# Feed-forward, pooling and state-space mixing, feed-forward layer with carried states

A Trainium2 kernel in Tile, and a series of changes to it. Each change is traced through the code, then its result is given.

The kernel runs a feed-forward block, a mixer with a windowed-pool branch and a chunked state-space branch, and a second feed-forward block over two token halves of 512 and 576 columns. Weights arrive by DMA through `load_w`, are split into a rounded part `wh` and a remainder `wl`, and each product is three matmul passes into a PSUM bank. PSUM tiles use the tags `pd` and `ps`; most SBUF tiles share the tag `act` with 61 slots. Side work such as norms, scan chunks and state stores is written as generators that `tick` steps between weight tiles. Tile derives the semaphores from each tile's reads and writes, and a slot passes on when its last reader has finished.

## The inputs

The reference program's inputs, by name, type and shape:

~~~text
x_prompt: float32 [1, 1024, 1024]
x_sample: float32 [8, 8, 1024]
state_pool: float32 [1, 8, 15, 1024]
state_conv: float32 [1, 8, 3, 3072]
state_ssm: float32 [1, 8, 32, 64, 128]
norm_ffn1: float32 [1, 1024]
ffn1_w_in: float32 [1, 1024, 5632]
ffn1_w_out: float32 [1, 2816, 1024]
norm_mix: float32 [1, 1024]
w_in: float32 [1, 1024, 8224]
pool_w_group: float32 [1, 4, 256, 256]
pool_scale: float32 [1, 1024]
pool_w_out: float32 [1, 1024, 1024]
conv_w: float32 [1, 4, 3072]
conv_b: float32 [1, 3072]
dt_bias: float32 [1, 32]
a_log: float32 [1, 32]
d_skip: float32 [1, 32]
ssd_norm: float32 [1, 2048]
ssd_w_out: float32 [1, 2048, 1024]
w_o: float32 [1, 1024, 1024]
norm_ffn2: float32 [1, 1024]
ffn2_w_in: float32 [1, 1024, 5632]
ffn2_w_out: float32 [1, 2816, 1024]
norm_final: float32 [1024]
~~~

## The kernel

This version passes the check below. Parts that the changes do not touch are left out, as marked.

~~~python
from contextlib import ExitStack
import concourse.bass as bass
import concourse.tile as tile
from concourse import mybir
from concourse.masks import make_identity
from concourse._compat import with_exitstack
F32 = mybir.dt.float32
F32R = mybir.dt.float32r
AF = mybir.ActivationFunctionType
ALU = mybir.AluOpType
P = 128
D = 1024
KD = D // P
FF = 2816
NFF = FF // P
SEQ = 1024
NB, NT = 8, 8
NS = NB * NT
EPS = 1e-6
HIST = 15
CH = 128
NH, NG, HPG, HD, DS = 32, 4, 8, 64, 128
CONVD = 3072
OFF_U, OFF_Z, OFF_X, OFF_B, OFF_C = 0, 1024, 3072, 5120, 5632
OFF_DT, OFF_G0, OFF_G1 = 6144, 6176, 7200
HALVES = (0, 1)
NTOK = (512, 576)
PIECES = (((0, 512),), ((0, 288), (288, 576)))
FF_BLOCKS = (3, 4, 4, 4, 4, 3)
N_ACT = 61
N_BIG = 3
N_W = 3
STEP = (6.5, 5.5)
STEP_S = 3.0
PACE = 2.5
X1_AT = 0.0
HP = 20
N_PD = 4
CONST_AT = 60.0
@with_exitstack
def tile_hybrid_pool_ssd_macaron(
    ctx: ExitStack,
    tc: tile.TileContext,
    x_prompt, x_sample, state_pool, state_conv, state_ssm,
    norm_ffn1, ffn1_w_in, ffn1_w_out, norm_mix, w_in, pool_w_group, pool_scale, pool_w_out,
    conv_w, conv_b, dt_bias, a_log, d_skip, ssd_norm, ssd_w_out, w_o,
    norm_ffn2, ffn2_w_in, ffn2_w_out, norm_final,
    c_tri, c_strict, c_tri_s, c_strict_s, c_bsel, c_invcnt,
    y_prompt, y_sample, new_pool_p, new_conv_p, new_ssm_p, new_pool_s, new_conv_s, new_ssm_s,
):
    nc = tc.nc
    V, S, T, G = nc.vector, nc.scalar, nc.tensor, nc.gpsimd
    dma = nc.sync.dma_start
    cp = ctx.enter_context(tc.tile_pool(name="const", bufs=1))
    sp = ctx.enter_context(tc.tile_pool(name="work", bufs=2))
    pp = ctx.enter_context(tc.tile_pool(name="psum", bufs=8, space=bass.MemoryType.PSUM))
    dp = ctx.enter_context(tc.tile_pool(name="dram", bufs=1, space=bass.MemoryType.DRAM))
    uid = [0]
    def nm(s):
        uid[0] += 1
        return f"{s}_{uid[0]}"
    def act(shape=(P, 576), dt=F32, name="a"):
        return sp.tile(list(shape), dt, tag="act", bufs=N_ACT, name=nm(name))
    def big(dt=F32, name="b"):
        return sp.tile([P, 4, 576], dt, tag="big", bufs=N_BIG, name=nm(name))
    def small(shape, name="s", bufs=2, dt=F32):
        return sp.tile(list(shape), dt, tag=name, bufs=bufs, name=nm(name))
    def psum(tag="ps", name="ps"):
        return pp.tile([P, 512], F32, tag=tag, bufs=N_PD if tag == "pd" else 8 - N_PD, name=nm(name))
    pe = [0.0]
    chains = []
    class Chain:
        def __init__(self, gen, delay):
            self.gen, self.due, self.done = gen, pe[0] + delay, False
        def step(self):
            try:
                self.due = pe[0] + (next(self.gen) or 0.0)
            except StopIteration:
                self.done = True
                chains.remove(self)
    def start(gen, delay=0.0):
        c = Chain(gen, delay)
        chains.append(c)
        return c
    def later(delay, fn):
        def g():
            fn()
            return
            yield
        return start(g(), delay)
    def finish(c):
        while not c.done:
            c.step()
    def tick():
        while chains:
            c = min(chains, key=lambda q: q.due)
            if c.due > pe[0]:
                return
            c.step()
    def mm(out, lhsT, rhs, start=True, stop=True):
        T.matmul(out, lhsT, rhs, start=start, stop=stop)
        pe[0] += max(out.free_size(), 64) / 2400.0 * (1 if rhs.dtype == F32R else 4)
    def tr(out, in_, idn):
        T.transpose(out, in_, idn)
        pe[0] += 0.107
    def const(shape, src, name):
        t = cp.tile(list(shape), F32, tag=name, name=name)
        nc.scalar.dma_start(t, src)
        return t
    ident = cp.tile([P, P], F32, tag="ident", name="ident")
    make_identity(nc, ident)
    ones = cp.tile([P, P], F32, tag="ones", name="ones")
    G.memset(ones, 1.0)
    rows = []
    def row_vec(src1d, n):
        rows.append((src1d, n))
        return sum(r[1] for r in rows[:-1])
# ... lines 118 to 128 left out
    cols = cp.tile([P, nr], F32, tag="cols", name="cols")
    def load_cols(lo_, hi_):
        rt = act((P, P), name="rows")
        at = 0
        for src, n in rows:
            if lo_ <= at < hi_:
                (dma if lo_ else nc.scalar.dma_start)(rt[at - lo_ : at - lo_ + n, :], src.rearrange("(k p) -> k p", p=P))
            at += n
        yield 8
        pt = psum("ps", "prow")
        tr(pt[:, : hi_ - lo_], rt[: hi_ - lo_, :], ident[: hi_ - lo_, : hi_ - lo_])
        V.tensor_copy(cols[:, lo_:hi_], pt[:, : hi_ - lo_])
    cwh = cp.tile([P, 5, 24], F32, tag="cwh", name="cwh")
    tri = cp.tile([P, P], F32, tag="tri", name="tri")
    strict = cp.tile([P, P], F32, tag="strict", name="strict")
    tri_s = cp.tile([NS, NS], F32, tag="tri_s", name="tri_s")
    strict_s = cp.tile([NS, NS], F32, tag="strict_s", name="strict_s")
    bsel = cp.tile([NS, NB], F32, tag="bsel", name="bsel")
    invcnt = cp.tile([P, 16], F32, tag="invcnt", name="invcnt")
    dtb = cp.tile([NH, 1], F32, tag="dtb", name="dtb")
    Abc = cp.tile([P, NH], F32, tag="Abc", name="Abc")
    Dcol = cp.tile([P, 16], F32, tag="Dcol", name="Dcol")
    xdtp = [cp.tile([P, 4, 2, P], F32, tag=f"xdtp{i}", name=f"xdtp{i}") for i in range(2)]
    xdt_n = [0]
    def load_consts():
# ... lines 154 to 167 left out
        V.tensor_scalar_mul(cwh[:, 4, :], cols[:, i_cb : i_cb + 24], 0.5)
        S.activation(Abc, Abc, AF.Exp)
        V.tensor_scalar_mul(Abc, Abc, -1.0)
    xspill = [[dp.tile([P, NTOK[h]], F32, tag=f"xs{h}_{m}", name=f"xspill{h}_{m}") for m in range(KD)] for h in HALVES]
    accd = [[dp.tile([P, NTOK[h]], F32, tag=f"ac{h}_{m}", name=f"accd{h}_{m}") for m in range(KD)] for h in HALVES]
    acs_d = [dp.tile([4, NH, CH], F32, tag=f"acsd{h}", name=f"acsd{h}") for h in HALVES]
    acs_sd = dp.tile([NH, NS], F32, tag="acssd", name="acssd")
    cd_sd = dp.tile([NH, NB], F32, tag="cdsd", name="cdsd")
    def load_w(w, k0, nk, c0, ncol=P):
        raw, wh, wl = (sp.tile([P, 4 * P], d, tag=t, bufs=N_W, name=nm(t))[:, : nk * ncol]
                       for t, d in (("wraw", F32), ("wh", F32R), ("wl", F32R)))
        dma(raw.rearrange("p (k c) -> p k c", c=ncol),
            w[k0 * P : (k0 + nk) * P, c0 : c0 + ncol].rearrange("(k p) c -> p k c", p=P))
        with tc.high_priority(HP):
            S.activation(wh, raw, AF.Copy)
            V.tensor_tensor(wl, raw, wh.bitcast(F32), op=ALU.subtract)
        return wh.rearrange("p (k c) -> p k c", c=ncol), wl.rearrange("p (k c) -> p k c", c=ncol)
    def products(out, Wh, Wl, kk, cs, xs, k, nk):
        for ps_, (W, lo_) in enumerate(((Wh, False), (Wh, True), (Wl, False))):
            for (h, fh, fl), pts in zip(xs, out):
                X = (fl if lo_ else fh)[k]
                for pt, (a, b) in zip(pts, PIECES[h]):
                    mm(pt[:, : b - a], W[:, kk, cs], X[:, a:b],
                       start=(k == 0 and ps_ == 0), stop=(k == nk - 1 and ps_ == 2))
    def banks(xs, tag, name):
        return [[psum(tag, name) for _ in PIECES[x[0]]] for x in xs]
    def dense(w, rk0, nk, c0, xs, tag="pd", name="pd"):
        out = banks(xs, tag, name)
        for kb in range(0, nk, 4):
            n4 = min(4, nk - kb)
            wh, wl = load_w(w, rk0 + kb, n4, c0)
            for kk in range(n4):
                products(out, wh, wl, kk, slice(0, P), xs, kb + kk, nk)
                tick()
        return out
    def dense2(w, rk0, c0, xs, tags=("pd", "pd"), name="pd"):
        wh, wl = load_w(w, rk0, 2, c0, 2 * P)
        for j in range(2):
            out = banks(xs, tags[j], name)
            for k in range(2):
                products(out, wh, wl, k, slice(j * P, (j + 1) * P), xs, k, 2)
            yield out
            tick()
    def split(src, hi, lo, scale=1.0):
        S.activation(hi, src, AF.Identity, scale=scale)
        if isinstance(scale, float) and scale == 1.0:
            V.tensor_tensor(lo, src, hi.bitcast(F32), op=ALU.subtract)
        else:
            V.scalar_tensor_tensor(lo, src, scale, hi.bitcast(F32), op0=ALU.mult, op1=ALU.subtract)
    def newton(ss, fr):
        r, t = fr
        S.activation(r, ss, AF.Sqrt)
        V.reciprocal(r, r)
        V.tensor_tensor(t, r, r, op=ALU.mult)
        V.tensor_tensor(t, t, ss, op=ALU.mult)
        V.tensor_scalar(t, t, -0.5, 1.5, op0=ALU.mult, op1=ALU.add)
        V.tensor_tensor(r, r, t, op=ALU.mult)
    def rstd(tiles, h, count, out, pace=1.0):
        N = NTOK[h]
        nch = 4 + h
        s = act((P, N), name="ssq")
        for i, x in enumerate(tiles):
            if i == 0:
                S.activation(s, x, AF.Square)
# ... lines 232 to 237 left out
        yield max(pace, 1.5)
        pt = psum("ps", "pss")
        for c in range(nch):
            n = P if c < 4 else NS
            mm(pt[:n, c : c + 1], s[:, c * P : c * P + n], ones[:, 0:1])
        sm = small((P, 3, 5), "rsm", 2)
# ... lines 244 to 247 left out
        if h == 1:
            V.tensor_scalar(sm[:NS, 2, 4:5], pt[:NS, 4:5], 1.0 / count, EPS, op0=ALU.mult, op1=ALU.add)
        newton(v, (sm[:, 0, :nch], sm[:, 1, :nch]))
        rb = act((P, 4, P), name="rb")
        rbs = small((NS, P), "rbs", 1) if h == 1 else None
        rbc = [rb[:, c, :] for c in range(4)] + [rbs]
        for c in range(nch):
            n = P if c < 4 else NS
            V.tensor_scalar_mul(rbc[c], ones[:n, :], sm[:n, 0, c : c + 1])
        yield 4.0
        r = act((P, N), name="r")
        for a, b in ((0, 4), (4, 5))[: 1 + h]:
            pt = psum("ps", "prb")
            for c in range(a, b):
                n = P if c < 4 else NS
                mm(pt[:, (c - a) * P : (c - a) * P + n], rbc[c], ident[:n, :n])
            S.copy(r[:, a * P : min(b * P, N)], pt[:, : min(b * P, N) - a * P])
        out.append(r)
        yield 1.5
    def norm_split(xt, h, gi, out, pace=1.0):
        N = NTOK[h]
# ... lines 269 to 271 left out
        for k in range(KD):
# ... lines 273 to 275 left out
            V.tensor_tensor(t, xt[k], rr[0], op=ALU.mult)
            split(t, a, b, cols[:, gi + k : gi + k + 1])
            hi.append(a)
            lo.append(b)
            yield pace
        out.append((h, hi, lo))
    def scaled(out, pts, h, r):
        for pt, (a, b) in zip(pts, PIECES[h]):
            V.tensor_tensor(out[:, a:b], pt[:, : b - a], r[:, a:b], op=ALU.mult)
    def func(out, pts, h, f, scale=1.0):
        for pt, (a, b) in zip(pts, PIECES[h]):
            S.activation(out[:, a:b], pt[:, : b - a], f, scale=scale)
    def h_tiles(nb):
        room = []
        for _ in range(N_BIG):
            t = big(F32R, "hb")
            room += [t[:, j, :] for j in range(4)]
        while len(room) < 4 * nb:
            room.append(act((P, 576), F32R, "hs"))
        out = []
        for h in HALVES:
            t = [[room.pop(0)[:, : NTOK[h]] for _ in range(nb)] for _ in range(2)]
            out.append((h, t[0], t[1]))
        return out
    def ffn(xt, xs, wi, wo, before, after, rs=None):
        blocks, b0 = [], 0
        for nb in FF_BLOCKS:
            blocks.append((b0, nb))
            b0 += nb
        for i, (b0, nb) in enumerate(blocks):
            hp = h_tiles(nb)
            for grp in ((0,), (1,)) if i == 0 else (HALVES,):
# ... lines 308 to 310 left out
                for j in range(nb):
                    ff = b0 + j
                    first = rs is not None and i == 0 and j == 0
                    pg = dense(wi, 0, KD, ff * P, gx, "pd", "pg")
                    if first:
                        pu = dense(wi, 0, KD, FF + ff * P, gx, "ps", "pu")
                    sg = []
                    for h, pts in zip(grp, pg):
                        g_ = act((P, NTOK[h]), name="g")
                        if rs:
# ... lines 321 to 325 left out
                    if not first:
                        pu = dense(wi, 0, KD, FF + ff * P, gx, "ps", "pu")
                    for h, pts, g_ in zip(grp, pu, sg):
                        if rs:
# ... lines 330 to 336 left out
            for grp in ((0,), (1,)) if last else (HALVES,):
                for m in range(KD):
                    po = dense(wo, b0, nb, m * P, [hp[h] for h in grp], ("pd", "ps")[m % 2], "po")
                    for h, pts in zip(grp, po):
                        x_ = xt[h][m]
# ... lines 342 to 348 left out
    def tok_rstd(src, n):
        ss = small((P, 4), "fss", 3)
        for q in range(2):
            junk = act((P, 512), name="junk")
            S.activation(junk[:n], src[q][:n], AF.Square, accum_out=ss[:n, q : q + 1])
        V.tensor_tensor(ss[:n, 2:3], ss[:n, 0:1], ss[:n, 1:2], op=ALU.add)
        V.tensor_scalar(ss[:n, 2:3], ss[:n, 2:3], 1.0 / D, EPS, op0=ALU.mult, op1=ALU.add)
        fr = small((P, 2), "fr", 3)
        newton(ss[:n, 2:3], (fr[:n, 0:1], fr[:n, 1:2]))
        return fr[:n, 0:1]
    def load_x(h):
        N = NTOK[h]
        xt[h] = [act((P, N), name=f"x{h}") for _ in range(KD)]
        blocks = [(x_prompt[0, (4 * h + i) * P : (4 * h + i + 1) * P, :], i * P, P) for i in range(4)]
        if h == 1:
            blocks.append((x_sample.rearrange("b t d -> (b t) d"), 512, NS))
        raws = []
        for src, c0, n in blocks:
# ... lines 367 to 370 left out
        yield 9.0 if h else 0.2
        for i, (src, c0, n) in enumerate(blocks):
            for q in range(2):
                pt = psum("ps", "ptx")
                for k in range(4):
                    tr(pt[:, k * P : k * P + n], raws[2 * i + q][:n, k * P : (k + 1) * P], ident[:n, :n])
# ... lines 377 to 388 left out
    def before1(h):
        if h == 0:
            finish(start(load_cols(0, nr0)))
            finish(start(load_x(0)))
            ch["r0"] = start(rstd(xt[0], 0, D, r1[0], 1.2))
            ch["x1"] = start(load_x(1), X1_AT)
        else:
            finish(ch["x1"])
            ch["r1"] = start(rstd(xt[1], 1, D, r1[1]))
            start(load_consts(), CONST_AT)
    def rs1(h):
        finish(ch[f"r{h}"])
        return r1[h][0]
    def after1(h):
        if h == 0:
            ch["hn"] = start(norm_split(xt[0], 0, i_gm, hn))
        for m in range(KD):
            dma(xspill[h][m], xt[h][m])
    ffn(xt, xs, ffn1_w_in[0], ffn1_w_out[0], before1, after1, rs1)
    finish(ch["hn"])
    W = w_in[0]
    uhist = cp.tile([P, KD, HIST], F32, tag="uhist", name="uhist")
    chist = cp.tile([P, 24, 3], F32, tag="chist", name="chist")
    hstate = [None] * NG
    wg = pool_w_group[0]
    def reload(h):
        t = []
        for m in range(KD):
            x_ = act((P, NTOK[h]), name="xr")
            dma(x_, xspill[h][m])
            t.append(x_)
        return t
    def evac_raw(pts, h, raw, off, raws, offs):
        if h == 0:
            S.copy(raw[:, off : off + 512], pts[0][:, :512])
            return
        S.copy(raw[:, off : off + 288], pts[0][:, :288])
        S.copy(raw[:, off + 288 : off + 512], pts[1][:, :224])
        S.copy(raws[:, :, offs : offs + NT], pts[1][:, 224:288].rearrange("p (b t) -> p b t", t=NT))
    def mix_dt(h, xs, out):
        N = NTOK[h]
        nch = 4 + h
        n = nch * NH
        pd = dense(W, 0, KD, OFF_DT, xs, name="pdt")[0]
        dfm = act((NH, N), name="dfm")
        for pt, (a, b) in zip(pd, PIECES[h]):
            S.activation(dfm[:, a:b], pt[:NH, : b - a], AF.Identity, bias=dtb)
        def chain():
            yield 8
            pt = psum("ps", "pdtT")
            x_ = act((P, 160), name="dtx")
            if h == 1:
# ... lines 441 to 443 left out
            if h == 1:
                tr(pt[:NS, 128:160], dfm[:, 512:576], ident[:NH, :NH])
            V.tensor_copy(x_[:, :128], pt[:, :128])
            if h == 1:
                V.tensor_copy(x_[:NS, 128:160], pt[:NS, 128:160])
            e, s, q, dA = (act((P, 160), name="dt" + c)[:, :n] for c in "esqA")
            dt = small((P, 160), "dt", 2)[:, :n]
            xx = x_[:, :n]
            S.activation(e, xx, AF.Abs)
            S.activation(e, e, AF.Exp, scale=-1.0)
            V.tensor_scalar_add(s, e, 2.0)
            V.reciprocal(s, s)
            V.tensor_tensor(s, s, e, op=ALU.mult)
            V.tensor_tensor(q, s, s, op=ALU.mult)
            V.tensor_scalar_mul(e, q, 1.0 / 15.0)
            for d in (13, 11, 9, 7, 5, 3):
                V.scalar_tensor_tensor(e, e, 1.0 / d, q, op0=ALU.add, op1=ALU.mult)
            V.scalar_tensor_tensor(e, e, 1.0, s, op0=ALU.add, op1=ALU.mult)
            V.tensor_scalar_max(q, xx, 0.0)
            V.scalar_tensor_tensor(dt, e, 2.0, q, op0=ALU.mult, op1=ALU.add)
            V.tensor_tensor(dA.rearrange("p (c h) -> p c h", h=NH), dt.rearrange("p (c h) -> p c h", h=NH),
                            Abc.unsqueeze(1).broadcast_to([P, nch, NH]), op=ALU.mult)
            yield 12
            acs = small((P, 160), "acs", 2)[:, :n]
            dtd = small((P, 160), "dtd", 2)[:, :n]
            cd = small((P, 128), "cd", 2)
            pa = psum("ps", "pacs")
            mm(pa[:, 0:128], tri, dA[:, :128])
            mm(pa[:, 128:256], strict, dA[:, :128])
            mm(pa[:, 256:384], ones, dA[:, :128])
            mm(pa[:, 384:512], dA[:, :128], tri)
            afm = act((P, P), name="afm")
            V.tensor_copy(acs[:, :128], pa[:, 0:128])
            S.activation(dtd[:, :128], pa[:, 128:256], AF.Exp)
            S.activation(cd, pa[:, 256:384], AF.Exp)
            V.tensor_copy(afm, pa[:, 384:512])
            dma(acs_d[h].rearrange("c h l -> (c h) l"), afm)
            V.tensor_tensor(dtd[:, :128], dtd[:, :128], dt[:, :128], op=ALU.mult)
            cdp = None
            if h == 1:
                ps_ = psum("ps", "pacss")
                ds_ = dA[:NS, 128:160]
                mm(ps_[:NS, 0:32], tri_s, ds_)
                mm(ps_[:NS, 32:64], strict_s, ds_)
                mm(ps_[:NH, 64:128], ds_, tri_s)
                mm(ps_[:NH, 128:136], ds_, bsel)
                V.tensor_copy(acs[:NS, 128:160], ps_[:NS, 0:32])
                S.activation(dtd[:NS, 128:160], ps_[:NS, 32:64], AF.Exp)
                V.tensor_tensor(dtd[:NS, 128:160], dtd[:NS, 128:160], dt[:NS, 128:160], op=ALU.mult)
                sfm = act((NH, 128), name="sfm")
                V.tensor_copy(sfm[:, 0:64], ps_[:NH, 64:128])
                S.activation(sfm[:, 64:72], ps_[:NH, 128:136], AF.Exp)
                dma(acs_sd, sfm[:, 0:64])
                dma(cd_sd, sfm[:, 64:72])
                cdp = small((P, 16, NB), "cdp", 1)
                csrc = cd_sd.rearrange("(q h) b -> h q b", h=2)
                for hh in range(2):
                    dma(cdp[hh * HD : (hh + 1) * HD], csrc[hh].partition_broadcast(HD))
            out.extend([dt, acs, dtd, cd, cdp])
        return start(chain())
    def mix_pool(h, xs, sin):
        N = NTOK[h]
        if h == 1:
            ost = [act((79, 512), name="ost") for _ in range(2)]
        fh, fl = [None] * KD, [None] * KD
        dh, dl = [None] * KD, [None] * KD
        def u_tile(k):
            w = 2 << (k // 2)
            raws = None
            if h == 1:
                raws = act((P, NB, HIST + NT), name="urs")
                pt = psum("ps", "puh")
                tr(pt[:, :120], sin[k // 4][:, (k % 4) * P : (k % 4 + 1) * P], ident[:120, :120])
                S.copy(raws[:, :, :HIST], pt[:, :120].rearrange("p (b r) -> p b r", r=HIST))
            pu = dense(W, 0, KD, OFF_U + k * P, xs, name="pu")[0]
            raw = act((P, HIST + 512), name="uraw")
            if h == 0:
                G.memset(raw[:, :HIST], 0.0)
            else:
# ... lines 523 to 526 left out
            else:
                st = small((P, 79), "ust", 2)
                V.tensor_copy(st[:, :HIST], raw[:, 512 : 512 + HIST])
                V.tensor_copy(st[:, HIST:].rearrange("p (b t) -> p b t", t=NT), raws[:, :, HIST:])
                def put():
                    pt = psum("ps", "pust")
                    tr(pt[:79, :P], st, ident)
                    S.copy(ost[k // 4][:, (k % 4) * P : (k % 4 + 1) * P], pt[:79, :P])
                later(4, put)
            dh[k], dl[k] = act((P, N), F32R, "dh"), act((P, N), F32R, "dl")
            dd = act((P, N), name="dd")
            cur, curs = raw, raws
            sh = 1
            while sh < w:
                nx = act((P, HIST + 512), name="us")
                V.tensor_tensor(nx[:, 2 * sh - 1 :], cur[:, 2 * sh - 1 : HIST + 512],
                                cur[:, sh - 1 : HIST + 512 - sh], op=ALU.add)
                if h == 1:
                    nxs = act((P, NB, HIST + NT), name="uss")
                    V.tensor_tensor(nxs[:, :, 2 * sh - 1 :], curs[:, :, 2 * sh - 1 :],
                                    curs[:, :, sh - 1 : HIST + NT - sh], op=ALU.add)
                    curs = nxs
                cur = nx
                sh *= 2
            V.scalar_tensor_tensor(dd[:, :512], cur[:, HIST:], 1.0 / w, raw[:, HIST:], op0=ALU.mult, op1=ALU.subtract)
            if h == 0:
                V.tensor_tensor(dd[:, : w - 1], cur[:, HIST : HIST + w - 1], invcnt[:, : w - 1], op=ALU.mult)
                V.tensor_tensor(dd[:, : w - 1], dd[:, : w - 1], raw[:, HIST : HIST + w - 1], op=ALU.subtract)
            else:
                V.scalar_tensor_tensor(dd[:, 512:].rearrange("p (b t) -> p b t", t=NT), curs[:, :, HIST:], 1.0 / w,
                                       raws[:, :, HIST:], op0=ALU.mult, op1=ALU.subtract)
            split(dd, dh[k], dl[k])
        def group(gi):
            sl = slice(gi * 2, gi * 2 + 2)
            for j, pg in enumerate(dense2(wg[gi], 0, 0, [(h, dh[sl], dl[sl])], ("ps", "ps"), name="pgm")):
                m = gi * 2 + j
                fh[m], fl[m] = act((P, N), F32R, "fh"), act((P, N), F32R, "fl")
                for pt, (a, b) in zip(pg[0], PIECES[h]):
                    split(pt[:, : b - a], fh[m][:, a:b], fl[m][:, a:b], cols[:, i_ps + m : i_ps + m + 1])
        t0 = [None] * KD
        def gate(m):
            pg = dense(W, 0, KD, OFF_G0 + m * P, xs, name="pg0")[0]
            t0[m] = act((P, N), name="t0")
            func(t0[m], pg, h, AF.Tanh, 0.5)
        for gi in range(4):
            u_tile(2 * gi)
            u_tile(2 * gi + 1)
            if gi:
                group(gi - 1)
        gate(0)
        gate(1)
        group(3)
        gate(2)
        if h == 1:
            def put():
                for q in range(2):
                    cs = slice(q * 512, (q + 1) * 512)
                    dma(new_pool_p[0, 0, :, cs], ost[q][:HIST, :])
                    for b in range(NB):
                        dma(new_pool_s[0, b, 7:HIST, cs], ost[q][HIST + b * NT : HIST + (b + 1) * NT, :])
                dma(new_pool_s[0, :, 0:7, :], state_pool[0, :, 8:HIST, :])
            later(0, put)
        for m in range(KD):
            if m + 3 < KD:
                gate(m + 3)
            pb = dense(pool_w_out[0], 0, KD, m * P, [(h, fh, fl)], name="pbp")[0]
            for pt, (a, b) in zip(pb, PIECES[h]):
                V.scalar_tensor_tensor(t0[m][:, a:b], t0[m][:, a:b], 1.0, pt[:, : b - a], op0=ALU.add, op1=ALU.mult)
            dma(accd[h][m], t0[m])
    def conv_tile(h, xs, ct, out, hs, st, si):
        N = NTOK[h]
# ... lines 598 to 615 left out
        for o, f in parts:
            S.activation(o, f(0), AF.Identity, bias=cwh[:, 4, ct : ct + 1], scale=cwh[:, 0, ct : ct + 1])
            for j in range(1, 4):
                V.scalar_tensor_tensor(o, f(j), cwh[:, j, ct : ct + 1], o, op0=ALU.mult, op1=ALU.add)
# ... lines 620 to 622 left out
    def proj_group(h, xs, g):
        N = NTOK[h]
        hist6 = st = None
        order = [16 + g, 20 + g] + [4 * g + j for j in range(4)]
        if h == 1:
# ... lines 628 to 635 left out
            def hist():
                pt = psum("ps", "pch")
                for i in range(6):
                    s_ = cin2[:, i * P : (i + 1) * P] if i < 2 else cin[:, (i - 2) * P : (i - 1) * P]
                    tr(pt[:, i * 24 : (i + 1) * 24], s_, ident[:24, :24])
                V.tensor_copy(hist6.rearrange("p i r -> p (i r)"), pt[:, :144])
# ... lines 642 to 647 left out
        if h == 1:
            def put():
                o1, o2 = act((27, 512), name="co1"), act((27, 256), name="co2")
                p1, p2 = psum("ps", "pco1"), psum("ps", "pco2")
                for i in range(2):
                    tr(p2[:27, i * P : (i + 1) * P], st[:, i, :], ident)
# ... lines 654 to 664 left out
    def ssd_a(h, g, c, Bf, Cf, xs4, dts):
        dt, acs, dtd, cd, cdp = dts
        smp = c == 4
        L = NS if smp else CH
        t0 = 512 if smp else c * CH
        tok = slice(t0, t0 + L)
        hc = c * NH + g * HPG
        hcs = slice(hc, hc + HPG)
        nq = 1 if smp else 2
        hq = HPG // nq
        abs_ = []
        for q in range(nq):
            ab = act((P, hq, L), name="ab")
            if smp:
                dma(ab, acs_sd[g * HPG : (g + 1) * HPG].partition_broadcast(P))
            else:
                r0 = g * HPG + q * hq
                dma(ab, acs_d[h][c, r0 : r0 + hq].partition_broadcast(P))
            abs_.append(ab)
        yield
        px = psum("ps", "pxT")
        for j in range(4):
            tr(px[:L, j * P : (j + 1) * P], xs4[:, j, tok], ident)
        pb = psum("ps", "pcb")
        mm(pb[:L, 0:L], Bf[:, tok], Cf[:, tok])
        tr(pb[:L, 128:256], Bf[:, tok], ident)
        cbm = small((P, P), "cbm", 2)
        V.tensor_tensor(cbm[:L, :L], pb[:L, :L], tri_s if smp else tri, op=ALU.mult)
        btok = small((P, P), "btok", 2)
        S.copy(btok[:L, :], pb[:L, 128:256])
        xp = xdtp[xdt_n[0] % 2]
        xdt_n[0] += 1
        xpo = xp.rearrange("p q h c -> p q (h c)")
        xpo = bass.AP(tensor=xpo.tensor, offset=xpo.offset, ap=[xpo.ap[0], [256, 4], [192, 2], [1, HD]])[:L]
        pxv = px[:L, :].rearrange("p (q h d) -> p q h d", h=2, d=HD)
        dtv = dt[:L, hcs].rearrange("p (q h) -> p q h", h=2).unsqueeze(3).broadcast_to([L, 4, 2, HD])
        V.tensor_tensor(xpo, pxv, dtv, op=ALU.mult)
        xd = act((P, 512), name="xd")
        V.tensor_tensor(xd[:L, :].rearrange("p (h d) -> p h d", d=HD), px[:L, :].rearrange("p (h d) -> p h d", d=HD),
                        dtd[:L, hcs].unsqueeze(2).broadcast_to([L, HPG, HD]), op=ALU.mult)
        ea = act((P, 4, L), name="ea")
        for q, ab in enumerate(abs_):
            av = ab.rearrange("p (q h) l -> p q h l", h=2)
            ev = ea[:, q * (hq // 2) : (q + 1) * (hq // 2), :]
            for hh in range(2):
                S.activation(ev[hh * HD : (hh + 1) * HD], av[hh * HD : (hh + 1) * HD, :, hh, :], AF.Exp)
            for i in range(hq):
                V.tensor_scalar(ab[:L, i, :], ab[:L, i, :], acs[:L, hc + q * hq + i : hc + q * hq + i + 1], 0.0,
                                op0=ALU.subtract, op1=ALU.min)
            S.activation(ab[:L], ab[:L], AF.Exp)
            V.tensor_tensor(ab[:L], ab[:L], cbm[:L, :L].unsqueeze(1).broadcast_to([L, hq, L]), op=ALU.mult)
        return abs_, xp, xd, ea, btok, L, tok
    def ssd_b(h, g, c, a, Cf, y4, dts):
        dt, acs, dtd, cd, cdp = dts
        abs_, xp, xd, ea, btok, L, tok = a
        smp = c == 4
        hc = c * NH + g * HPG
        hcs = slice(hc, hc + HPG)
        ysl = y4[:, :, tok]
        first = h == 0 and c == 0
        hold = hstate[g]
        if smp:
            bblk = [act((NS, 4, P), name="bblk") for _ in range(2)]
            for i in range(2):
                V.tensor_tensor(bblk[i], btok[:NS, :].unsqueeze(1).broadcast_to([NS, 4, P]),
                                bsel[:, i * 4 : i * 4 + 4].unsqueeze(2).broadcast_to([NS, 4, P]), op=ALU.mult)
            po = psum("ps", "pyos")
            units = [(pr, bh) for pr in range(4) for bh in range(2)]
            def src(u):
                gp = g * 4 + u[0]
                return state_ssm[0, u[1] * 4 : u[1] * 4 + 4, 2 * gp : 2 * gp + 2].rearrange("b h p n -> (h p) b n")
            def load(u):
                t = act((P, 4, P), name="h0")
                dma(t, src(u))
                return t
            def turn(h0):
                pt = psum("ps", "ph0T")
                for b in range(4):
                    tr(pt[:, b * P : (b + 1) * P], h0[:, b, :], ident)
                hT = act((P, 4, P), name="h0T")
                S.copy(hT.rearrange("p b n -> p (b n)"), pt)
                return hT
            h0s = {0: load(units[0]), 1: load(units[1])}
            yield STEP_S
            hTs = {0: turn(h0s[0])}
            for i, (pr, bh) in enumerate(units):
                if i + 2 < len(units):
                    h0s[i + 2] = load(units[i + 2])
# ... lines 753 to 757 left out
                for b in range(4):
                    bb = bh * 4 + b
                    mm(po[:, pr * L + bb * NT : pr * L + (bb + 1) * NT], hT[:, b, :],
                       Cf[:, 512 + bb * NT : 512 + (bb + 1) * NT])
                pn = psum("ps", "pnew")
                mm(pn, xd[:NS, pr * P : (pr + 1) * P], bblk[bh].rearrange("p b n -> p (b n)"))
                for b in range(4):
                    V.scalar_tensor_tensor(h0[:, b, :], h0[:, b, :], cdp[:, gp, bh * 4 + b : bh * 4 + b + 1],
# ... lines 766 to 768 left out
        elif not first:
            po = psum("ps", "pyo")
            for pr in range(4):
                mm(po[:, pr * L : (pr + 1) * L], hold[:, pr * P : (pr + 1) * P], Cf[:, tok])
        py = psum("ps", "pyd")
        for i in range(HPG):
            m_ = abs_[i // abs_[0].shape[1]][:L, i % abs_[0].shape[1], :]
# ... lines 776 to 783 left out
        if smp:
            return
        pst = psum("ps", "pst")
        mm(pst, btok, xd)
        hn_ = act((P, 512), name="hst")
        if first:
            S.copy(hn_, pst)
        else:
            V.tensor_tensor(hn_.rearrange("p (h d) -> p h d", d=HD), hold.rearrange("p (h d) -> p h d", d=HD),
                            cd[:, hcs].unsqueeze(2).broadcast_to([P, HPG, HD]), op=ALU.mult)
            V.tensor_tensor(hn_, hn_, pst, op=ALU.add)
        hstate[g] = hn_
    def ssd_group(h, g, Bf, Cf, xs4, y4, dts):
        N = NTOK[h]
        for j in range(4):
            S.activation(y4[:, j, :N], xs4[:, j, :N], AF.Copy, scale=Dcol[:, g * 4 + j : g * 4 + j + 1])
        yield 4
        prev = None
# ... lines 802 to 818 left out
        if h == 1:
            pt = psum("ps", "pfin")
            for j in range(4):
                tr(pt[:, j * P : (j + 1) * P], hstate[g][:, j * P : (j + 1) * P], ident)
# ... lines 823 to 826 left out
    def gating(h, g, y4, z4, out):
        N = NTOK[h]
# ... lines 829 to 844 left out
    def mix_half(h, hn, prep_next):
        N = NTOK[h]
# ... lines 847 to 849 left out
        def z_tiles(g):
            z4 = []
            for j in range(4):
                pz = dense(W, 0, KD, OFF_Z + (g * 4 + j) * P, xs, name="pz")[0]
                z = act((P, N), name="z")
                func(z, pz, h, AF.Tanh, 0.5)
                for pt, (a, b) in zip(pz, PIECES[h]):
                    V.scalar_tensor_tensor(z[:, a:b], z[:, a:b], 1.0, pt[:, : b - a], op0=ALU.add, op1=ALU.mult)
                z4.append(z)
            return z4
        def ssd_out(g, yn):
            for m in range(KD):
                pb = dense(ssd_w_out[0], g * 4, 4, m * P, [yn], name="pso")[0]
                if g == 0:
                    acc2[m] = act((P, N), name="acc2")
                for pt, (a, b) in zip(pb, PIECES[h]):
                    if g == 0:
                        S.copy(acc2[m][:, a:b], pt[:, : b - a])
                    else:
                        V.tensor_tensor(acc2[m][:, a:b], acc2[m][:, a:b], pt[:, : b - a], op=ALU.add)
        def gate1(m):
            pg = dense(W, 0, KD, OFF_G1 + m * P, xs, name="pg1")[0]
            t1[m] = act((P, N), name="t1")
            func(t1[m], pg, h, AF.Tanh, 0.5)
        dts = []
        sin = []
# ... lines 876 to 900 left out
        def merge_head():
            for m in range(KD):
                ac = act((P, N), name="ac")
                dma(ac, accd[h][m])
                V.scalar_tensor_tensor(acc2[m], t1[m], 1.0, acc2[m], op0=ALU.add, op1=ALU.mult)
                V.tensor_tensor(acc2[m], acc2[m], ac, op=ALU.add)
                yield 1.5
# ... lines 908 to 912 left out
        for m in range(KD):
            pb = dense(ssd_w_out[0], (NG - 1) * 4, 4, m * P, [yn[0]], name="pso")[0]
            if m == 0:
                finish(ch)
            a_, b_ = act((P, N), F32R, "mh"), act((P, N), F32R, "ml")
            for pt, (a, b) in zip(pb, PIECES[h]):
                V.scalar_tensor_tensor(t1[m][:, a:b], t1[m][:, a:b], 1.0, pt[:, : b - a], op0=ALU.add, op1=ALU.mult)
            V.tensor_tensor(t1[m], t1[m], acc2[m], op=ALU.add)
            split(t1[m], a_, b_, 0.5)
            mh.append(a_)
            ml.append(b_)
        nxt = prep_next()
# ... lines 925 to 936 left out
    def prep_b():
        return start(norm_split(reload(1), 1, i_gm, hb, PACE))
    def prep_a2():
        xt[0] = reload(0)
        return start(norm_split(xt[0], 0, i_g2, ha2, PACE))
# ... lines 942 to 948 left out
    def before2(h):
        if h == 1:
            finish(cb)
            xs2[1] = hb2[0]
    def final(h):
# ... lines 954 to 958 left out
        if h == 1:
            blocks.append((y_sample.rearrange("b t d -> (b t) d"), 512, NS))
        yield 2
        for dst, c0, n in blocks:
            pts = []
            for q in range(2):
                pt = psum("ps", "ptf")
                for k in range(4):
                    tr(pt[:n, k * P : (k + 1) * P], xt[h][q * 4 + k][:, c0 : c0 + n], ident)
# ... lines 968 to 975 left out
    def after2(h):
        fin.append(start(final(h)))
# ... lines 978 to 980 left out
_INS = ['x_prompt', 'x_sample', 'state_pool', 'state_conv', 'state_ssm', 'norm_ffn1', 'ffn1_w_in',
# ... lines 982 to 984 left out
_OUTS = [((1, 1024, 1024), 'float32'), ((8, 8, 1024), 'float32'), ((1, 1, 15, 1024), 'float32'),
         ((1, 1, 3, 3072), 'float32'), ((1, 1, 32, 64, 128), 'float32'), ((1, 8, 15, 1024), 'float32'),
         ((1, 8, 3, 3072), 'float32'), ((1, 8, 32, 64, 128), 'float32')]
def _constants():
    import numpy as np
    i = np.arange(128)
    tri = (i[:, None] <= i[None, :]).astype(np.float32)
    strict = (i[:, None] > i[None, :]).astype(np.float32)
    j = np.arange(64)
    same = j[:, None] // 8 == j[None, :] // 8
    tri_s = (same & (j[:, None] <= j[None, :])).astype(np.float32)
    strict_s = (same & (j[:, None] > j[None, :])).astype(np.float32)
    bsel = (j[:, None] // 8 == np.arange(8)[None, :]).astype(np.float32)
    inv = (1.0 / np.arange(1, 17)).astype(np.float32)
    return {"tri": tri, "strict": strict, "tri_s": tri_s, "strict_s": strict_s, "bsel": bsel, "invcnt": inv}
def kernel(**inputs):
    import numpy as _np
    import concourse.bacc as _bacc
    import concourse.tile as _tile
    from concourse import mybir as _mybir
    from concourse.bass_utils import run_bass_kernel_spmd as _run
# ... lines 1006 to 1008 left out
    for name, a in named:
        arrays[f"in_{name}_dram"] = a
        args.append(nc.dram_tensor(f"in_{name}_dram", a.shape, _mybir.dt.from_np(a.dtype), kind="ExternalInput").ap())
    for i, (shape, dtype) in enumerate(_OUTS):
        dt = _mybir.dt.from_np(_np.dtype(dtype))
        args.append(nc.dram_tensor(f"out_{i}_dram", shape, dt, kind="ExternalOutput").ap())
# ... lines 1015 to 1019 left out
~~~

## The check

Each version is built for the chip and then run in the instruction-level simulator with its race detector on. The run must end, and the outputs must be finite and agree with the reference within bounds. A version can fail by a data race (a PSUM bank conflict among them), a semaphore race, a deadlock, NaN or inf, wrong values, a read of memory that it has not written, or a refusal by the build. The simulator fills memory that was never written with NaN and refuses most reads of bytes that still belong to an earlier tile. Tile gives a tile its slot at its first write; tiles of one tag take their slots in the order in which the code first writes them, while other ready work may be reordered; a deadlock over slots is found when the kernel is built.

## Change 1, to the kernel above

This one passes the check and is taken as given; later changes start from it.

~~~diff
--- before.py
+++ after.py
@@ -66,7 +66,7 @@
     def small(shape, name="s", bufs=2, dt=F32):
         return sp.tile(list(shape), dt, tag=name, bufs=bufs, name=nm(name))
     def psum(tag="ps", name="ps"):
-        return pp.tile([P, 512], F32, tag=tag, bufs=N_PD if tag == "pd" else 8 - N_PD, name=nm(name))
+        return pp.tile([P, 512], F32, tag=tag, bufs=4, name=nm(name))
     pe = [0.0]
     chains = []
     class Chain:
~~~

## Change 2, on top of change 1

~~~diff
--- before.py
+++ after.py
@@ -34,8 +34,7 @@
 STEP_S = 3.0
 PACE = 2.5
 X1_AT = 0.0
-HP = 20
-N_PD = 4
+HP = 100
 CONST_AT = 60.0
 @with_exitstack
 def tile_hybrid_pool_ssd_macaron(
@@ -473,7 +472,7 @@
             mm(pa[:, 256:384], ones, dA[:, :128])
             mm(pa[:, 384:512], dA[:, :128], tri)
             afm = act((P, P), name="afm")
-            V.tensor_copy(acs[:, :128], pa[:, 0:128])
+            V.tensor_scalar_mul(acs[:, :128], pa[:, 0:128], -1.0)
             S.activation(dtd[:, :128], pa[:, 128:256], AF.Exp)
             S.activation(cd, pa[:, 256:384], AF.Exp)
             V.tensor_copy(afm, pa[:, 384:512])
@@ -487,7 +486,7 @@
                 mm(ps_[:NS, 32:64], strict_s, ds_)
                 mm(ps_[:NH, 64:128], ds_, tri_s)
                 mm(ps_[:NH, 128:136], ds_, bsel)
-                V.tensor_copy(acs[:NS, 128:160], ps_[:NS, 0:32])
+                V.tensor_scalar_mul(acs[:NS, 128:160], ps_[:NS, 0:32], -1.0)
                 S.activation(dtd[:NS, 128:160], ps_[:NS, 32:64], AF.Exp)
                 V.tensor_tensor(dtd[:NS, 128:160], dtd[:NS, 128:160], dt[:NS, 128:160], op=ALU.mult)
                 sfm = act((NH, 128), name="sfm")
~~~

The change stores `acs` negated for prompt and sample columns, raises `HP` to 100 and deletes `N_PD`. Two things are to be checked: whether the `op0=ALU.subtract` in `ssd_a` that reads `acs` still yields the difference of cumulative sums that the decay `Exp` needs, and whether the `wraw`, `wh` and `wl` slots in `load_w` can still be taken and released in order under the new priority.

`mm(pa[:, 0:128], tri, dA[:, :128])` puts the running sum A_s on each partition s. `mm(pa[:, 384:512], dA[:, :128], tri)` gives the same sums by row, which reach `ab` through `afm` and `acs_d` as A_l. Only `acs` is now multiplied by -1.0, so `op0=ALU.subtract` forms A_l - (-A_s) = A_l + A_s. `Abc` is negative and `dt` is a softplus, so the sum is at most 0 and the minimum with 0.0 leaves it alone. `Exp` yields exp(A_l + A_s); on the diagonal, where the weight must be 1, it is exp(2A_l). Columns 128 to 159, for the samples, go the same way.

`load_w` has three slots per tag. Both conversions read only `raw` and `wh`, and slots of a tag are taken in code order, so `HP` forms no circle.

`ssd_b` reads these tiles as `m_`, so the scan output is finite but wrong for prompt and samples, in `y_prompt` and `y_sample`. The state sum `mm(pst, btok, xd)` takes its decay from `dtd`, not `acs`, and stays right.

Verdict: it gives wrong values.

Result: the version gave wrong values.

~~~text
output 0 (1, 1024, 1024): relative error 2.682e-02 (under 2e-2 is asked for); farthest at (0, 258, 105): 1.014162540435791 for 1.3167582750320435
output 1 (8, 8, 1024): relative error 2.082e-02 (under 2e-2 is asked for); farthest at (6, 1, 771): 1.3204325437545776 for 1.0202003717422485
output 2 (1, 1, 15, 1024): relative error 4.946e-07 (under 2e-2 is asked for); farthest at (0, 0, 7, 1000): -0.18567359447479248 for -0.18567121028900146
output 3 (1, 1, 3, 3072): relative error 5.033e-07 (under 2e-2 is asked for); farthest at (0, 0, 2, 831): 1.872769832611084 for 1.8727726936340332
output 4 (1, 1, 32, 64, 128): relative error 4.945e-06 (under 2e-2 is asked for); farthest at (0, 0, 22, 18, 107): 2.2687768936157227 for 2.2687957286834717
[cut]
~~~

## Change 3, on top of change 1

~~~diff
--- before.py
+++ after.py
@@ -34,8 +34,7 @@
 STEP_S = 3.0
 PACE = 2.5
 X1_AT = 0.0
-HP = 20
-N_PD = 4
+HP = 100
 CONST_AT = 60.0
 @with_exitstack
 def tile_hybrid_pool_ssd_macaron(
@@ -473,7 +472,7 @@
             mm(pa[:, 256:384], ones, dA[:, :128])
             mm(pa[:, 384:512], dA[:, :128], tri)
             afm = act((P, P), name="afm")
-            V.tensor_copy(acs[:, :128], pa[:, 0:128])
+            V.tensor_scalar_mul(acs[:, :128], pa[:, 0:128], -1.0)
             S.activation(dtd[:, :128], pa[:, 128:256], AF.Exp)
             S.activation(cd, pa[:, 256:384], AF.Exp)
             V.tensor_copy(afm, pa[:, 384:512])
@@ -487,7 +486,7 @@
                 mm(ps_[:NS, 32:64], strict_s, ds_)
                 mm(ps_[:NH, 64:128], ds_, tri_s)
                 mm(ps_[:NH, 128:136], ds_, bsel)
-                V.tensor_copy(acs[:NS, 128:160], ps_[:NS, 0:32])
+                V.tensor_scalar_mul(acs[:NS, 128:160], ps_[:NS, 0:32], -1.0)
                 S.activation(dtd[:NS, 128:160], ps_[:NS, 32:64], AF.Exp)
                 V.tensor_tensor(dtd[:NS, 128:160], dtd[:NS, 128:160], dt[:NS, 128:160], op=ALU.mult)
                 sfm = act((NH, 128), name="sfm")
@@ -709,10 +708,9 @@
             for hh in range(2):
                 S.activation(ev[hh * HD : (hh + 1) * HD], av[hh * HD : (hh + 1) * HD, :, hh, :], AF.Exp)
             for i in range(hq):
-                V.tensor_scalar(ab[:L, i, :], ab[:L, i, :], acs[:L, hc + q * hq + i : hc + q * hq + i + 1], 0.0,
-                                op0=ALU.subtract, op1=ALU.min)
-            S.activation(ab[:L], ab[:L], AF.Exp)
-            V.tensor_tensor(ab[:L], ab[:L], cbm[:L, :L].unsqueeze(1).broadcast_to([L, hq, L]), op=ALU.mult)
+                S.activation(ab[:L, i, :], ab[:L, i, :], AF.Exp, bias=acs[:L, hc + q * hq + i : hc + q * hq + i + 1])
+            V.scalar_tensor_tensor(ab[:L], ab[:L], 1.0, cbm[:L, :L].unsqueeze(1).broadcast_to([L, hq, L]),
+                                   op0=ALU.min, op1=ALU.mult)
         return abs_, xp, xd, ea, btok, L, tok
     def ssd_b(h, g, c, a, Cf, y4, dts):
         dt, acs, dtd, cd, cdp = dts
~~~

The change stores `acs` negated, adds it as the bias of a per-head `Exp` in `ssd_a`, moves the minimum after the exponential, sets `HP` to 100 and deletes `N_PD`. Two things are to be checked: whether masked entries of `ab` whose `Exp` overflows become finite before multiplying `cbm`, and whether both column ranges of `acs` carry the sign the bias needs.

`ab` holds A_l along its free axis and the bias is now -A_s, so each per-head `Exp` computes exp(A_l - A_s) with nothing clamped first. `dA` is negative, so for the entries that `tri` masks, s > l, the exponent is positive. At l = 0 and s = 127 it adds 127 steps of `dt` times the size of `Abc`. A float32 exponential overflows above 88.7. Softplus is 0.693 at zero input, so a head whose `Abc` is -1.01 already reaches 127 × 0.70 = 88.9. For such a head the far masked corner of `ab` in a prompt chunk is written as inf by `S.activation(ab[:L, i, :], ab[:L, i, :], AF.Exp, ...)`.

The following `op0=ALU.min` with 1.0 would turn inf into 1.0, and the zero in `cbm` would clear it, so no inf would reach `m_`. The check, however, fails a version for an inf, and that inf stands in `ab` when the activation ends.

Both `acs[:, :128]` and `acs[:NS, 128:160]` are multiplied by -1.0, so the sign is right in each; the overflow alone decides.

Verdict: it produces NaN or inf.

Result: the version produced NaN or inf.

~~~text
NonfiniteError: dt.float32@ab_1381_8792_set+128:[[512, 128], [1, 128]]_acted has 180 nonfinite elements, 1.0986328125%
~~~

## Change 4, on top of change 1

~~~diff
--- before.py
+++ after.py
@@ -34,8 +34,7 @@
 STEP_S = 3.0
 PACE = 2.5
 X1_AT = 0.0
-HP = 20
-N_PD = 4
+HP = 100
 CONST_AT = 60.0
 @with_exitstack
 def tile_hybrid_pool_ssd_macaron(
@@ -487,7 +486,7 @@
                 mm(ps_[:NS, 32:64], strict_s, ds_)
                 mm(ps_[:NH, 64:128], ds_, tri_s)
                 mm(ps_[:NH, 128:136], ds_, bsel)
-                V.tensor_copy(acs[:NS, 128:160], ps_[:NS, 0:32])
+                V.tensor_scalar_mul(acs[:NS, 128:160], ps_[:NS, 0:32], -1.0)
                 S.activation(dtd[:NS, 128:160], ps_[:NS, 32:64], AF.Exp)
                 V.tensor_tensor(dtd[:NS, 128:160], dtd[:NS, 128:160], dt[:NS, 128:160], op=ALU.mult)
                 sfm = act((NH, 128), name="sfm")
@@ -709,10 +708,9 @@
             for hh in range(2):
                 S.activation(ev[hh * HD : (hh + 1) * HD], av[hh * HD : (hh + 1) * HD, :, hh, :], AF.Exp)
             for i in range(hq):
-                V.tensor_scalar(ab[:L, i, :], ab[:L, i, :], acs[:L, hc + q * hq + i : hc + q * hq + i + 1], 0.0,
-                                op0=ALU.subtract, op1=ALU.min)
-            S.activation(ab[:L], ab[:L], AF.Exp)
-            V.tensor_tensor(ab[:L], ab[:L], cbm[:L, :L].unsqueeze(1).broadcast_to([L, hq, L]), op=ALU.mult)
+                S.activation(ab[:L, i, :], ab[:L, i, :], AF.Exp, bias=acs[:L, hc + q * hq + i : hc + q * hq + i + 1])
+            V.scalar_tensor_tensor(ab[:L], ab[:L], 1.0, cbm[:L, :L].unsqueeze(1).broadcast_to([L, hq, L]),
+                                   op0=ALU.min, op1=ALU.mult)
         return abs_, xp, xd, ea, btok, L, tok
     def ssd_b(h, g, c, a, Cf, y4, dts):
         dt, acs, dtd, cd, cdp = dts
~~~

The change negates `acs` in the sample columns, makes it the bias of a per-head `Exp` in `ssd_a` with the minimum afterwards, sets `HP` to 100 and deletes `N_PD`. Two things are to be checked: whether `acs[:, :128]` and `acs[:NS, 128:160]` both hold the sign the bias needs, and whether entries of `ab` that overflow in `Exp` are finite before multiplying `cbm`.

Prompt chunks have c from 0 to 3, so `hc + q * hq + i` runs over columns 0 to 127 of `acs`. Those are still written by `V.tensor_copy(acs[:, :128], pa[:, 0:128])` and hold +A_s. The sample chunk has c = 4 and reads columns 128 to 159, which are now -A_s. The new activation adds its bias to `ab`, which holds A_l. Samples get exp(A_l - A_s), the decay wanted. Prompt chunks get exp(A_l + A_s): on the diagonal, where the weight must be 1, it is exp(2A_l).

In prompt chunks both sums are at most 0, because `Abc` is negative, so `Exp` stays at or below 1 and cannot overflow; the minimum with 1.0 changes nothing and hides nothing. In the sample chunk `tri_s` sums within blocks of 8 tokens, so the exponent spans at most 8 steps, which pass 88.7 only at an average of 11 or more a step, and `op0=ALU.min` caps the result at 1.0 before `op1=ALU.mult` applies `cbm`.

`ssd_b` reads the prompt tiles as `m_`, so the prompt's scan output, and with it `y_prompt`, is finite but wrong.

Verdict: it gives wrong values.

Result: the version gave wrong values.

~~~text
output 0 (1, 1024, 1024): relative error 2.682e-02 (under 2e-2 is asked for); farthest at (0, 258, 105): 1.014162540435791 for 1.3167582750320435
output 1 (8, 8, 1024): relative error 1.378e-06 (under 2e-2 is asked for); farthest at (1, 4, 679): -1.1428310871124268 for -1.1428372859954834
output 2 (1, 1, 15, 1024): relative error 4.946e-07 (under 2e-2 is asked for); farthest at (0, 0, 7, 1000): -0.18567359447479248 for -0.18567121028900146
output 3 (1, 1, 3, 3072): relative error 5.033e-07 (under 2e-2 is asked for); farthest at (0, 0, 2, 831): 1.872769832611084 for 1.8727726936340332
output 4 (1, 1, 32, 64, 128): relative error 4.945e-06 (under 2e-2 is asked for); farthest at (0, 0, 22, 18, 107): 2.2687768936157227 for 2.2687957286834717
[cut]
~~~

## Change 5, on top of change 1

~~~diff
--- before.py
+++ after.py
@@ -34,8 +34,8 @@
 STEP_S = 3.0
 PACE = 2.5
 X1_AT = 0.0
-HP = 20
-N_PD = 4
+HP = 50
+ACT_MIN = 2
 CONST_AT = 60.0
 @with_exitstack
 def tile_hybrid_pool_ssd_macaron(
@@ -558,7 +558,7 @@
             split(dd, dh[k], dl[k])
         def group(gi):
             sl = slice(gi * 2, gi * 2 + 2)
-            for j, pg in enumerate(dense2(wg[gi], 0, 0, [(h, dh[sl], dl[sl])], ("ps", "ps"), name="pgm")):
+            for j, pg in enumerate(dense2(wg[gi], 0, 0, [(h, dh[sl], dl[sl])], name="pgm")):
                 m = gi * 2 + j
                 fh[m], fl[m] = act((P, N), F32R, "fh"), act((P, N), F32R, "fl")
                 for pt, (a, b) in zip(pg[0], PIECES[h]):
~~~

The change moves the PSUM tiles of `group` from tag `ps` to `dense2`'s default `pd`, sets `HP` to 50, adds `ACT_MIN` and deletes `N_PD`. Two things are to be checked: whether each `pd` bank taken in `group` can be released by `split` without waiting on a later `pd` tile, and whether the `wraw`, `wh` and `wl` slots in `load_w` stay obtainable under the new priority.

`dense2` is a generator: for each j it opens its banks, issues the passes for k = 0 and 1, and yields. A half with h = 1 has two pieces, so j = 0 takes two `pd` banks and j = 1 two more, four in all for four slots; h = 0 takes one and one. Between the two, `group` calls `split` on every piece. Its `scale` is a column of `cols`, so the bank is read by `S.activation` and by `V.scalar_tensor_tensor`. Their operands are that bank, `cols`, `fh[m]` and `fl[m]`; a later `pd` tile is not among them. Both readers precede j = 1 in the code, so the banks can come free without waiting on a later `pd` tile.

One `load_w` of 2 × 256 = 512 columns fills one of three slots per tag and serves both j. `wraw` is released by the two conversions; `wh` and `wl` by the matmuls of j = 1, which wait for operands written earlier in the code and for banks that `split` and earlier evacuations free. `HP` reorders ready work, while slots of a tag are still taken in code order. `ACT_MIN` is only defined.

Verdict: it passes the check.

Result: the version passed the check.
